# A change to a kernel

A Trainium2 kernel in raw Bass. Each change is traced through the code before it is run; then its result is given, and at the end why.

## The inputs

From the reference program:

~~~python
D_MODEL = 2048
BATCH = 1
SEQ = 128
DEPTH = 1
DEC_BATCH = 1
DEC_SEQ = 512
PAST_LEN = 128
GRID_W = 64
NA_HEADS = 8
NA_HEAD_DIM = 64
NA_WIDTH = NA_HEADS * NA_HEAD_DIM
NA_WIN_ROWS = 8
NA_WIN_COLS = 16
SG_GROUPS = 4
SG_GROUP_DIM = 128
SG_WIDTH = SG_GROUPS * SG_GROUP_DIM
SG_CHUNK = 128
RW_HEADS = 16
RW_HEAD_DIM = 64
RW_WIDTH = RW_HEADS * RW_HEAD_DIM
DECAY_LORA = 64
AAA_LORA = 64
GATE_LORA = 128
N_EXPERTS = 16
D_EXPERT = 1024
CAPACITY_FACTOR = 2
N_MOD = 6
NORM_EPS = 1e-6
GN_EPS = 64e-5
IN_COLS = 3 * NA_WIDTH + 2 * SG_WIDTH + 3 * RW_WIDTH + DECAY_LORA + AAA_LORA + GATE_LORA
kernel_name = 'hybrid_diffusion_natten_sgu_rwkv7_ec_step'
_drawn_inputs = setup_inputs
def setup_inputs(seed: int = 0) -> dict:
    key = jax.random.key(seed)
    ks = iter(jax.random.split(key, 40))
    L, D = DEPTH, D_MODEL
    def nrm(shape, scale):
        return scale * jax.random.normal(next(ks), shape, jnp.float32)
    return {
        'x_prompt': nrm((BATCH, SEQ, D), 1.0),
        'x_sample': nrm((DEC_BATCH, DEC_SEQ, D), 1.0),
        'cache_k': nrm((DEC_BATCH, L, PAST_LEN, NA_HEADS, NA_HEAD_DIM), 1.0),
        'cache_v': nrm((DEC_BATCH, L, PAST_LEN, NA_HEADS, NA_HEAD_DIM), 1.0),
        'state_wkv': nrm((DEC_BATCH, L, 2, RW_HEADS, RW_HEAD_DIM, RW_HEAD_DIM), 1.0),
        'c': nrm((DEC_BATCH, D), 1.0),
        'c_ctx': nrm((D,), 1.0),
        'w_ada': nrm((L, D, N_MOD * D), 0.5 * D ** -0.5),
        'b_ada': nrm((L, N_MOD * D), 0.02),
        'g_pre_mix': 1.0 + nrm((L, D), 0.02),
        'g_post_mix': 1.0 + nrm((L, D), 0.02),
        'g_pre_ffn': 1.0 + nrm((L, D), 0.02),
        'g_post_ffn': 1.0 + nrm((L, D), 0.02),
        'w_in': nrm((L, D, IN_COLS), D ** -0.5),
        'na_rpb': nrm((L, NA_HEADS, 2 * NA_WIN_ROWS - 1, 2 * NA_WIN_COLS - 1), 0.1),
        'sg_gain': 1.0 + nrm((L, SG_WIDTH), 0.02),
        'sg_w': nrm((L, SG_GROUPS, SG_CHUNK, SG_CHUNK), SG_CHUNK ** -0.5),
        'sg_b': 1.0 + nrm((L, SG_GROUPS, SG_CHUNK), 0.02),
        'rw_w0': jax.random.uniform(next(ks), (L, 2, RW_WIDTH), jnp.float32, -5.0, 0.0),
        'rw_w2': nrm((L, 2, DECAY_LORA, RW_WIDTH), 0.1 * DECAY_LORA ** -0.5),
        'rw_a0': nrm((L, 2, RW_WIDTH), 0.1),
        'rw_a2': nrm((L, 2, AAA_LORA, RW_WIDTH), 0.5 * AAA_LORA ** -0.5),
        'rw_g2': nrm((L, GATE_LORA, RW_WIDTH), GATE_LORA ** -0.5),
        'rw_kk': 0.85 + nrm((L, RW_WIDTH), 0.02),
        'rw_ka': 1.0 + nrm((L, RW_WIDTH), 0.02),
        'rw_rk': nrm((L, RW_HEADS, RW_HEAD_DIM), 0.1),
        'rw_ln_w': 1.0 + nrm((L, RW_WIDTH), 0.02),
        'rw_ln_b': nrm((L, RW_WIDTH), 0.02),
        'w_out': nrm((L, D, D), D ** -0.5),
        'w_router': nrm((L, D, N_EXPERTS), D ** -0.5),
        'w_gate': nrm((L, N_EXPERTS, D, D_EXPERT), D ** -0.5),
        'w_up': nrm((L, N_EXPERTS, D, D_EXPERT), D ** -0.5),
        'w_down': nrm((L, N_EXPERTS, D_EXPERT, D), D_EXPERT ** -0.5),
    }
def setup_inputs(seed=0):
    import zlib
    import numpy as np
    out = dict(_drawn_inputs(seed))
    spreads = {}
    factors = {'g_post_mix': 2.748,
     'g_post_ffn': 8.0,
     'na_rpb': 4.195,
     'sg_gain': 4.995,
     'sg_b': 3.567,
     'rw_w2': 6.546,
     'rw_kk': 3.505,
     'rw_ln_w': 4.347,
     'rw_ln_b': 8.0}
    for name, (base, spread) in spreads.items():
        noise = np.random.default_rng([zlib.crc32(name.encode()), seed]).standard_normal(out[name].shape)
        drawn = base * np.exp(spread * noise) if base else spread * noise
        out[name] = __import__('jax').numpy.asarray(drawn.astype(out[name].dtype))
    for name, factor in factors.items():
        out[name] = (out[name] * factor).astype(out[name].dtype)
    return out
~~~

## The kernel

This version passes the check below. Parts that the changes do not touch are left out, as marked.

~~~python
from contextlib import ExitStack
import numpy as np
import concourse.bass as bass
from concourse import mybir
F32 = mybir.dt.float32
ALU = mybir.AluOpType
ACT = mybir.ActivationFunctionType
AX_X = mybir.AxisListType.X
P = 128
D = 2048
KD = D // P
TP, TS = 128, 512
T = TP + TS
NT = T // P
GRID_W, NAH, DH = 64, 8, 64
NAW = NAH * DH
SGG = 4
RW = 1024
NPAIR = RW // P
CK = 64
NCK = T // CK
NCP = TP // CK
NE, DE = 16, 1024
CAPS, CAPP = 2 * TS // NE, 2 * TP // NE
NCOL = 3 * NAW + 2 * 512 + 3 * RW + 256
NAW_C = 16
NORM_EPS, GN_EPS = 1e-6, 64e-5
NEG = -1.0e30
W2 = 2 * GRID_W - 1
NR = 2 * (TS // GRID_W) - 1
ZQ, ZK, ZU, ZR, ZKC, ZV, ZX = 0, 4, 8, 12, 20, 28, 36
NZ = 38
class Chain:
    def __init__(self, eng, sem):
        self.eng, self.sem, self.n = eng, sem, 0
    def link(self, ins):
        self.n += 1
        ins.then_inc(self.sem, 1)
        self.eng.wait_ge(self.sem, self.n)
def dram_ap(ap, offset, dims):
# ... lines 41 to 50 stand in the diff
        def sem(name):
            return nc.alloc_semaphore(name)
        cond = sb("ada_cond", [2 * KD, P])
        cond_s = sb("ada_cond_silu", [2 * KD, P])
        ident = sb("ada_ident", [P, P])
        cond_t = sb("ada_cond_t", [P, 2, KD])
# ... lines 57 to 128 stand in the diff
    MR = 4
    WB = 256
    NBLK = NCOL // WB
    KINDS = "zzvzs" + "z" * 7
    H0 = 5
    ZROW = [ZQ, ZK, None, ZU, None]
    with ExitStack() as ctx:
        def sb(name, shape):
            return ctx.enter_context(nc.sbuf_tensor(name, shape, F32))
        def sem(name):
            return nc.alloc_semaphore(name)
        ident = sb("pj_ident", [P, P])
        xt = sb("pj_x", [P, 2, D])
        junk = sb("pj_junk", [P, D])
        ssq = sb("pj_ssq", [P, NT])
        rstd = sb("pj_rstd", [P, NT])
        rr = sb("pj_rr", [P, NT])
        modr = sb("pj_modr", [5 * KD, P])
# ... lines 147 to 149 left out
        ring = sb("pj_ring", [P, 2, KD, WB])
        stage = sb("pj_stage", [P, 4, 768])
        cond = sb("pj_cond", [P, 2 * KD])
# ... lines 153 to 155 left out
        ps = ctx.enter_context(nc.psum_tensor("pj_ps", [P, 8, 512], F32))
# ... lines 157 to 160 left out
        turned, h_act, h_dve = sem("pj_turned"), sem("pj_hact"), sem("pj_hdve")
# ... lines 162 to 183 left out
        def _(sp):
            for t in range(NT):
                if t >= 2:
                    sp.wait_ge(turned, 4 * (t - 1))
                sp.dma_start(xt[:, t % 2, :], x_rows(t)).then_inc(x_in[t % 2], 16)
                if t == 0:
                    sp.dma_start(ident[:], ident_d).then_inc(const_in, 16)
                    for i, (cnd, part) in enumerate(((0, 0), (0, 1), (1, 0), (1, 1))):
                        sp.dma_start(modr[i * KD:(i + 1) * KD, :],
                                     mod_d[cnd, part * D:(part + 1) * D].rearrange("(k p) -> k p", p=P)).then_inc(const_in, 16)
                    sp.dma_start(modr[4 * KD:5 * KD, :], g_pre.rearrange("o (k p) -> (o k) p", p=P)).then_inc(const_in, 16)
                    sp.dma_start(cond[:], cond_d).then_inc(const_in, 16)
                if t == 1:
                    for b in range(2):
                        sp.dma_start(ring[:, b, :, :], w_cols(b)).then_inc(w_got[b], 16)
            def load(h, half, kind):
                sp.wait_ge(col_done, 4 * h + 2 * half - 2)
                sp.dma_start(ring[:, half, :, :], w_cols(2 * h + half)).then_inc(w_got[half], 16)
# ... lines 202 to 209 left out
            sp.wait_ge(turned, 4 * NT)
            sp.wait_ge(col_done, 2 * (NBLK - 1))
            for i in range(4):
                sp.dma_start(m_tiles[i], bcast_rows(b_ada, (2 + i) * D, D, 2)).then_inc(m_bias, 16)
            for i in range(4):
                sp.wait_ge(m_rows, i + 1)
                sp.dma_start(mod_d[:, (2 + i) * D:(3 + i) * D], m_tiles[i]).then_inc(m_out, 16)
# ... lines 217 to 237 left out
        def _(act):
            for t in range(NT):
# ... lines 240 to 243 left out
                for q in (0, 2):
                    act.wait_ge(turned, 4 * t + q + 1)
                    act.wait_ge(mod_ready, 1)
                    for j in range(4):
                        k, cnd = 4 * q + j, min(t, 1)
                        a = nc.scalar.activation(hT[:, k, t * P:(t + 1) * P], ps[:, (4 * t + q) % 4, j * P:(j + 1) * P],
                                                 ACT.Identity, scale=gsc[:, cnd, k:k + 1],
                                                 bias=modt[:, 2 * cnd, k:k + 1])
# ... lines 252 to 267 left out
        def _(dve):
            ch = Chain(dve, dchain)
# ... lines 270 to 307 left out
            def accumulate(g, k):
                w = m_ring[:, (k // 2) % MR, k % 2, :]
                for cnd in range(2):
                    acc = m_acc[:, bass.ds(g, 1), cnd, :].rearrange("p o n -> p (o n)")
# ... lines 312 to 326 left out
            for i in range(4):
                dve.wait_ge(m_summed, i + 1)
                base = 4 * ((i + 1) % 2)
                nc.vector.tensor_tensor(m_tiles[i], ps[0:2, base:base + 4, :].rearrange("p b n -> p (b n)"), m_tiles[i], ALU.add).then_inc(m_rows, 1)
        @block.tensor
        def _(pe):
            pe.wait_ge(const_in, 16 * 7)
            pe.transpose(ps[:, 4, 0:5 * KD], modr[:], ident[0:5 * KD, 0:5 * KD]).then_inc(mod_turned, 1)
            for t in range(NT):
                pe.wait_ge(rs_done, 3 * t + 3)
                for q in range(4):
                    if t:
                        pe.wait_ge(h_dve if q % 2 else h_act, 2 * (t - 1) + q // 2 + 1)
                    for j in range(4):
                        k = 4 * q + j
                        mm = pe.transpose(ps[:, (4 * t + q) % 4, j * P:(j + 1) * P], xt[:, t % 2, k * P:(k + 1) * P], ident[:])
                    mm.then_inc(turned, 1)
            pe.wait_ge(h_act, 2 * NT)
            pe.wait_ge(h_dve, 2 * NT)
            def multiply(h, half, kind):
# ... lines 347 to 351 left out
                for j in range(2):
                    if kind == "z":
                        for dst, t0, t1 in ((ps[:, base + 2 * j, :], TP, T), (ps[:, base + 2 * j + 1, 0:TP], 0, TP)):
                            for k in range(KD):
                                mm = pe.matmul(dst, ring[:, half, k, j * P:(j + 1) * P], hT[:, k, t0:t1],
                                               start=(k == 0), stop=(k == KD - 1))
                    else:
                        for t, bank, c0 in (((0, 0, 0), (1, 1, 0)), ((2, 2, 0), (3, 2, WB), (4, 3, 0)))[j]:
                            for k in range(KD):
                                mm = pe.matmul(ps[:, base + bank, c0:c0 + WB], hT[:, k, t * P:(t + 1) * P], ring[:, half, k, :],
                                               start=(k == 0), stop=(k == KD - 1))
                    mm.then_inc(col_done, 1)
            over_blocks(pe, multiply)
            pe.wait_ge(picked, 1)
            pe.wait_ge(mac, 32 * NMG)
            for i in range(4):
                if i == 0:
                    pe.wait_ge(ev_act, 2 * (NBLK - 1))
                    pe.wait_ge(ev_dve, 2 * (NBLK - 1))
                elif i == 1:
                    pe.wait_ge(ev_act, 2 * NBLK)
                    pe.wait_ge(ev_dve, 2 * NBLK)
                else:
                    pe.wait_ge(m_rows, i - 1)
                for b in range(4):
                    g, c0 = (i * D + b * 512) // MC, (i * D + b * 512) % MC
                    for cnd in range(2):
# ... lines 379 to 386 stand in the diff
        def sem(name):
            return nc.alloc_semaphore(name)
        ident = sb("gk_ident", [P, P])
        vs = sb("gk_vs", [P, NT, SGG, P])
        sq = sb("gk_sq", [P, NT, SGG, P])
        gain = sb("gk_gain", [P, SGG, P])
        ws = sb("gk_ws", [P, SGG, P])
        wst = sb("gk_wst", [P, SGG, P])
        brow = sb("gk_brow", [1, SGG, P])
        ones = sb("gk_ones", [1, P])
        ss, sr, rs = sb("gk_ss", [P, NT * SGG]), sb("gk_sr", [P, NT * SGG]), sb("gk_rs", [P, NT * SGG])
# ... lines 398 to 470 stand in the diff
                for t in range(NT):
                    dst = ps[:, 4 + g, 0:P] if t == 0 else ps[:, g, (t - 1) * P:t * P]
                    pe.matmul(dst, vs[:, t, g, :], wst[:, g, :], start=True, stop=False)
                    mm = pe.matmul(dst, ones[:], brow[:, g, :], start=False, stop=True)
                    if t == 0 or t == NT - 1:
# ... lines 476 to 495 stand in the diff
            nc.vector.memset(blk[0:DH, 0:DH], 1.0)
# ... lines 497 to 527 stand in the diff
                nc.vector.tensor_tensor(ob[:, g, 0:TP], ps[:, 4 + g, 0:TP], ut[:, g, 0:TP], ALU.mult).then_inc(gated, 1)
                dve.wait_ge(mixd, 2 * g + 2)
                nc.vector.tensor_tensor(ob[:, g, TP:T], ps[:, g, :], ut[:, g, TP:T], ALU.mult).then_inc(gated, 1)
def block_attention(nc, z_d, v_d, cache_k, cache_v, ident_d, bias_d, o_d, new_k, new_v):
    GR = TS // GRID_W
    QS = DH ** -0.5
    U = NT
    NB = 4
    with ExitStack() as ctx:
        def sb(name, shape):
            return ctx.enter_context(nc.sbuf_tensor(name, shape, F32))
        def sem(name):
            return nc.alloc_semaphore(name)
        ident = sb("at_ident", [P, P])
        colmask = sb("at_colmask", [P, GRID_W])
        bias = sb("at_bias", [P, NB, TS + TP])
        qt = sb("at_qt", [P, T])
        ktile = sb("at_kt", [P, T])
# ... lines 546 to 555 left out
        ps_s = ctx.enter_context(nc.psum_tensor("at_ps_s", [P, 2, 1024], F32))
        ps_t = ctx.enter_context(nc.psum_tensor("at_ps_t", [P, 1024], F32))
        ps_o = ctx.enter_context(nc.psum_tensor("at_ps_o", [P, 2, 512], F32))
        pre_in = sem("at_pre_in")
        pair_in, pair_used, bias_ready, bias_used = (sem(f"at_{n}") for n in ("pairin", "pairused", "biasrdy", "biasused"))
        bias_in = [sem(f"at_biasin{i}") for i in range(NB)]
        kct_t, kct_r, q_ready = sem("at_kctt"), sem("at_kctr"), sem("at_qready")
        scored, maxed, negd, expd, rcd, normed, turned, ptd, pvd = (sem(f"at_{n}") for n in
# ... lines 564 to 570 left out
        def _(sp):
            def load_bias(p, n):
                sp.wait_ge(bias_used, p * 8 + n + 1)
                for r2 in range(2):
                    row = (2 * p + n // 4) * NR + (GR - 1) - 2 * (n % 4) - r2
                    sp.dma_start(bias[r2 * GRID_W:(r2 + 1) * GRID_W, n % NB, 0:TS].rearrange("c (r k) -> c r k", k=GRID_W),
                                 toep[bass.ds(row, GR)].rearrange("r c k -> c r k")).then_inc(bias_in[n % NB], 16)
            sp.dma_start(ident[:], ident_d).then_inc(pre_in, 16)
            with sp.Fori(0, NAH // 2) as p:
# ... lines 580 to 583 left out
                sp.dma_start(qt[:], z_d[bass.ds(ZQ + p, 1)].rearrange("o p t -> p (o t)")).then_inc(pair_in, 16)
                sp.dma_start(ktile[:], z_d[bass.ds(ZK + p, 1)].rearrange("o p t -> p (o t)")).then_inc(pair_in, 16)
# ... lines 586 to 590 left out
            sp.wait_ge(nk_out, 16 * (NAH // 2))
            sp.wait_ge(nv_out, 16 * (NAH // 2))
            sp.wait_ge(o_out, 16 * (NAH // 2))
        @block.gpsimd
        def _(pool):
# ... lines 596 to 600 left out
            for r2 in range(2):
                rows = slice(r2 * GRID_W, (r2 + 1) * GRID_W)
# ... lines 603 to 609 left out
            pool.sem_inc(bias_used, NB)
            with pool.Fori(0, NAH // 2) as p:
                for n in range(8):
                    pool.wait_ge(bias_in[n % NB], p * 64 + (n // NB + 1) * 32)
# ... lines 614 to 628 left out
        def _(pe):
            pe.wait_ge(pre_in, 16)
            with pe.Fori(0, NAH // 2) as p:
# ... lines 632 to 637 left out
                def scores(u):
# ... lines 639 to 641 left out
                    if tile == 0:
                        mm = pe.matmul(ps_s[:, s, 512:512 + TP], qpad[:, hh, 0:TP], ktile[:, 0:TP], start=True, stop=True)
                    else:
                        pe.matmul(ps_s[:, s, 0:512], qpad[:, hh, tile * P:(tile + 1) * P], ktile[:, TP:T], start=True, stop=True)
                        mm = pe.matmul(ps_s[:, s, 512:512 + P], qpad[:, hh, tile * P:(tile + 1) * P], kct[:], start=True, stop=True)
                    mm.then_inc(scored, 1)
                def values(u):
# ... lines 649 to 652 left out
                    for j in range(first, 5):
                        tr = pe.transpose(ps_t[:, j * P:(j + 1) * P], pr[:, u % 2, j * P:(j + 1) * P], ident[:])
# ... lines 655 to 661 left out
                    for j in range(first, 5):
# ... lines 663 to 668 left out
                        mm = pe.matmul(dst, vv, pt[:, u % 2, j * P:(j + 1) * P], start=(j == first), stop=(j == 4))
# ... lines 670 to 744 left out
def block_rwkv(nc, z_d, kk_d, par_d, w2, a2, state, ident_d, o_raw_d, state_out):
# ... lines 746 to 751 left out
    HEADS = (slice(0, DH), slice(DH, P))
# ... lines 753 to 778 left out
    with ExitStack() as ctx:
        def sb(name, shape):
            return ctx.enter_context(nc.sbuf_tensor("rw_" + name, shape, F32))
        def sem(name):
            return nc.alloc_semaphore("rw_" + name)
        eye, par, pp = sb("eye", [P, DH]), sb("par", [P, 72]), sb("pp", [P, 10])
# ... lines 785 to 789 left out
        rt, kt, vt, kk = sb("rt", [P, T]), sb("kt", [P, T]), sb("vt", [P, T]), sb("kk", [P, T])
# ... lines 791 to 802 left out
        tt = sb("tt", [P, 2, NCK, CK])
# ... lines 804 to 810 left out
        once_in, loads, loads_free, made = sem("once"), sem("loads"), sem("loadsfree"), sem("made")
        job, act_ev, dve_ev = sem("job"), sem("actev"), sem("dveev")
        par_ready, xwa_ready = sem("parrdy"), sem("xwardy")
# ... lines 814 to 1212 left out
        def sb(name, shape):
            return ctx.enter_context(nc.sbuf_tensor("ro_" + name, shape, F32))
        def sem(name):
            return nc.alloc_semaphore("ro_" + name)
        par, g2s, sx = sb("par", [P, 72]), sb("g2s", [P, RW]), sb("sx", [P, T])
        mean_w, sum_w, eps = sb("mean_w", [P, P]), sb("sum_w", [P, P]), sb("eps", [P, 1])
        o, rt, kt, vt = (sb(n, [P, 2, T]) for n in ("o", "r", "k", "v"))
        sq, rs, bo = (sb(n, [P, 2, T]) for n in ("sq", "rs", "bo"))
        ps = [ctx.enter_context(nc.psum_tensor(f"ro_{n}", [P, 1024], F32)) for n in ("mean", "var", "bonus", "gate")]
        once, made, sx_done, ch = sem("once"), sem("made"), sem("sx"), sem("ch")
# ... lines 1223 to 1303 left out
        def sb(name, shape):
            return ctx.enter_context(nc.sbuf_tensor("op_" + name, shape, F32))
        def sem(name):
            return nc.alloc_semaphore("op_" + name)
        ot, stage = sb("ot", [P, KD, T]), sb("stage", [P, 2, NT, WB])
        gains = sb("gains", [P, D])
        ps = ctx.enter_context(nc.psum_tensor("op_ps", [P, 8, 512], F32))
# ... lines 1311 to 1370 left out
        def sb(name, shape):
            return ctx.enter_context(nc.sbuf_tensor("mi_" + name, shape, F32))
        def sem(name):
            return nc.alloc_semaphore("mi_" + name)
        ident, wr, eps = sb("ident", [P, P]), sb("wr", [P, KD, NE]), sb("eps", [P, 1])
# ... lines 1376 to 1381 left out
        ps = ctx.enter_context(nc.psum_tensor("mi_ps", [P, 8, 512], F32))
        once, made, rows_ready = sem("once"), sem("made"), sem("rows")
        loads = (sem("load0"), sem("load1"))
        ss1, sd1, x1r, ss2, sd2, h2r, turned, h2te, routed, mxd, expd, affd, atd, ate = (sem(n) for n in
            ("ss1", "sd1", "x1", "ss2", "sd2", "h2", "turned", "h2te", "routed", "mxd", "expd", "affd", "atd", "ate"))
# ... lines 1387 to 1481 left out
def load_expert(sp, weights, ring, slot_in, e, r, n, used=None):
# ... lines 1483 to 1495 left out
def block_select(nc, afft_d, ident_d, weights, ring, slot_in, tok, gate, ffn_d):
    ROWS = CAPS + CAPP
    with ExitStack() as ctx:
        def sb(name, shape, dt=F32):
            return ctx.enter_context(nc.sbuf_tensor("se_" + name, shape, dt))
        ident, wk = sb("ident", [P, P]), sb("wk", [NE, T])
# ... lines 1502 to 1504 left out
        ps = ctx.enter_context(nc.psum_tensor("se_ps", [P, 512], F32))
        once, found, turned, done, zeroed, out = (nc.alloc_semaphore("se_" + n) for n in ("once", "found", "turned", "done", "zeroed", "out"))
# ... lines 1507 to 1541 left out
def block_experts(nc, tok, gate, h2_d, ident_d, weights, ring, slot_in, ffn_d):
    RING = len(slot_in)
    GU, DN = 16, 8
    PER = GU + DN
    M = CAPS + CAPP
    GROUPS = (slice(0, 32), slice(32, 64), slice(64, M))
    with ExitStack() as ctx:
        def sb(name, shape):
            return ctx.enter_context(nc.sbuf_tensor("ex_" + name, shape, F32))
        def sem(name):
            return nc.alloc_semaphore("ex_" + name)
        ident, gcol = sb("ident", [P, P]), sb("gcol", [M, 1])
# ... lines 1554 to 1556 left out
        ps = ctx.enter_context(nc.psum_tensor("ex_ps", [P, 8, 512], F32))
        once, slot_used = sem("once"), sem("used")
        x_in, x_turned, x_act, x_dve = sem("xin"), sem("xturned"), sem("xa"), sem("xv")
        g_ready, gu_done, silu_done, up1_done, hid_done = sem("g"), sem("gu"), sem("silu"), sem("up1"), sem("hid")
# ... lines 1561 to 1601 left out
        def _(pe):
# ... lines 1603 to 1641 left out
            def down(e, n0, it, between=None):
# ... lines 1643 to 1647 left out
                for k in range(8):
                    slot_ready(n0 + k, it)
                    w = ring[:, (n0 + k) % RING]
                    for c in range(3):
                        for rows in GROUPS:
                            pe.matmul(ps[rows, 3 + c, :], hidt[:, k, rows], w[:, c * 512:(c + 1) * 512], start=(k == 0), stop=(k == 7))
                        rows = GROUPS[c]
                        mm = pe.matmul(ps[96:96 + rows.stop - rows.start, 3 + c, :], hidt[:, k, rows], w[:, 3 * 512:4 * 512], start=(k == 0), stop=(k == 7))
# ... lines 1656 to 1724 left out
        def _(dve):
# ... lines 1726 to 1728 left out
            def hidden(e):
                nc.vector.tensor_copy(gcol[:], gate[:, bass.ds(e, 1)]).then_inc(g_ready, 1)
                dve.wait_ge(g_ready, e + 1)
                for h in range(2):
                    dve.wait_ge(silu_done, 2 * e + h + 1)
# ... lines 1734 to 1763 left out
def block_final(nc, x1_d, ffn_d, mod_d, g_post_ffn, y_prompt, y_sample):
    with ExitStack() as ctx:
        def sb(name, shape):
            return ctx.enter_context(nc.sbuf_tensor("fi_" + name, shape, F32))
        def sem(name):
            return nc.alloc_semaphore("fi_" + name)
        g2, gp = sb("g2", [P, 2, D]), sb("gp", [P, D])
        x, f, junk, st, eps = sb("x", [P, NT, D]), sb("f", [P, NT, D]), sb("junk", [P, D]), sb("st", [P, NT, 3]), sb("eps", [P, 1])
        once, made, ss, done, out = (sem(n) for n in ("once", "made", "ss", "done", "out"))
# ... lines 1773 to 1784 left out
        def _(pool):
            pool.dma_start(gp[:], bcast_rows(g_post_ffn, 0, D)).then_inc(once, 16)
            for cnd in range(2):
                pool.dma_start(g2[:, cnd, :], bcast_rows(mod_d, cnd * 6 * D + 5 * D, D)).then_inc(once, 16)
        @block.scalar
        def _(act):
            act.wait_ge(made, 1)
            for t in range(NT):
                act.wait_ge(loads[t], 32)
                nc.scalar.activation(junk[:], f[:, t, :], ACT.Square, accum_out=st[:, t, 0:1]).then_inc(ss, 1)
                act.wait_ge(ss, 2 * t + 1)
                nc.scalar.activation(st[:, t, 1:2], st[:, t, 0:1], ACT.Sqrt, scale=1.0 / D, bias=eps[:]).then_inc(ss, 1)
        @block.vector
        def _(dve):
            link = Chain(dve, nc.alloc_semaphore("fi_ch")).link
            nc.vector.memset(eps[:], NORM_EPS).then_inc(made, 1)
            dve.wait_ge(once, 48)
            for cnd in range(2):
                last = nc.vector.tensor_tensor(g2[:, cnd, :], g2[:, cnd, :], gp[:], ALU.mult)
            link(last)
            for t in range(NT):
                dve.wait_ge(ss, 2 * t + 2)
                link(nc.vector.reciprocal(st[:, t, 2:3], st[:, t, 1:2]))
                link(nc.vector.scalar_tensor_tensor(f[:, t, :], f[:, t, :], st[:, t, 2:3], g2[:, min(t, 1), :], ALU.mult, ALU.mult))
                nc.vector.tensor_tensor(x[:, t, :], x[:, t, :], f[:, t, :], ALU.add).then_inc(done, 1)
def trunk(nc, a, s):
    with nc.cleanup_on_exit():
# ... lines 1812 to 1828 stand in the diff
    states = "a b d h v k -> (a b d) h v k"
    block_rwkv(nc, s["z"], s["kk"], s["par"], a["rw_w2"], a["rw_a2"], a["state_wkv"].rearrange(states), s["ident"],
               s["o_raw"], a["new_state_wkv"].rearrange(states))
def trunk_experts(nc, a, s):
    with ExitStack() as ctx:
        consts = ctx.enter_context(nc.sbuf_tensor("mix_consts", [P, 2, 3, D], F32))
        with nc.sbuf_tensor("w_out_ring", [P, 2, KD, 512], F32) as w_ring:
            w_got = [nc.alloc_semaphore(f"w_out_got{i}") for i in range(2)]
            block_rwkv_output(nc, s["z"], s["o_raw"], s["par"], a["rw_g2"], a["w_out"], w_ring, w_got, s["o"])
            block_output_projection(nc, s["o"], a["w_out"], w_ring, w_got, s["mod"], a["g_post_mix"], a["g_pre_ffn"], consts, s["mixed"])
        block_middle(nc, a["x_prompt"], a["x_sample"], s["mixed"], consts, a["w_router"],
                     s["ident"], s["x1"], s["h2"], s["afft"])
    with ExitStack() as ctx:
        ring = ctx.enter_context(nc.sbuf_tensor("experts_ring", [P, 12, 2048], F32))
        tok = ctx.enter_context(nc.sbuf_tensor("experts_tok", [CAPS + CAPP, NE], mybir.dt.uint32))
        gate = ctx.enter_context(nc.sbuf_tensor("experts_gate", [CAPS + CAPP, NE], F32))
        slot_in = [nc.alloc_semaphore(f"experts_slot{i}") for i in range(12)]
        weights = (a["w_gate"], a["w_up"], a["w_down"])
        block_select(nc, s["afft"], s["ident"], weights, ring, slot_in, tok, gate, s["ffn"])
        block_experts(nc, tok, gate, s["h2"], s["ident"], weights, ring, slot_in, s["ffn"])
    block_final(nc, s["x1"], s["ffn"], s["mod"], a["g_post_ffn"], a["y_prompt"], a["y_sample"])
_INS = ["x_prompt", "x_sample", "cache_k", "cache_v", "state_wkv", "c", "c_ctx", "w_ada", "b_ada", "g_pre_mix", "g_post_mix",
        "g_pre_ffn", "g_post_ffn", "w_in", "na_rpb", "sg_gain", "sg_w", "sg_b", "rw_w0", "rw_w2", "rw_a0", "rw_a2", "rw_g2",
        "rw_kk", "rw_ka", "rw_rk", "rw_ln_w", "rw_ln_b", "w_out", "w_router", "w_gate", "w_up", "w_down"]
_OUTS = [("y_prompt", (1, TP, D)), ("y_sample", (1, TS, D)), ("new_cache_k", (1, 1, TP, NAH, DH)),
         ("new_cache_v", (1, 1, TP, NAH, DH)), ("new_state_wkv", (1, 1, 2, 16, DH, DH))]
_SCRATCH = [("mod", (2, 6 * D)), ("cond", (P, 2 * KD)), ("ident", (P, P)), ("z", (NZ, P, T)), ("v", (NT, P, NAW)), ("vs", (NT, P, 512)),
            ("bias", (NAH * 15, GRID_W * (2 * GRID_W - 1))), ("par", (P, 72)), ("kk", (NPAIR, P, T)), ("o", (KD, P, T)),
            ("o_raw", (NPAIR, P, T)), ("mixed", (NT, P, D)), ("x1", (NT, P, D)), ("h2", (NT, P, D)), ("afft", (NE, T)), ("ffn", (NT, P, D))]
# ... lines 1858 to 1872 left out
~~~

## The check

Each version is built for the chip and then run in the instruction-level simulator with its race detector on. The run must end, and the outputs must be finite and agree with the reference within bounds. A version can fail by a data race, a semaphore race, a deadlock, NaN or inf, wrong values, a read of memory that it has not written, or a refusal by the build. The simulator fills memory that was never written with NaN and refuses most reads of bytes that still belong to an earlier tile.

## Change 1, to the kernel above

~~~diff
--- before.py
+++ after.py
@@ -41,10 +41,11 @@
     return bass.AP(tensor=ap.tensor, offset=ap.offset + offset, ap=[list(d) for d in dims])
 def bcast_rows(ap, offset, n, rows=P):
     return dram_ap(ap, offset, [[0, rows], [1, n]])
-def block_modulation(nc, c, c_ctx, w_ada, b_ada, mod_d, cond_d, ident_d):
-    G, NB = 1, 8
+def block_modulation(nc, c, c_ctx, w_ada, b_ada, vectors, rpb, mod_d, cond_d, ident_d, bias_d, par_d):
+    NB, TILES = 8, 4
     GC = NB * 512
     RING = 4
+    NV = sum(v_rows for _, v_rows in vectors)
     with ExitStack() as ctx:
         def sb(name, shape):
             return ctx.enter_context(nc.sbuf_tensor(name, shape, F32))
@@ -57,72 +58,82 @@
         ring = sb("ada_ring", [P, RING, GC])
         bias = sb("ada_bias", [2, GC])
         rows = sb("ada_rows", [2, GC])
-        acc = ctx.enter_context(nc.psum_tensor("ada_acc", [P, NB, 512], F32))
+        vrow, par, table = sb("ada_vrow", [NV, P]), sb("ada_par", [P, NV]), sb("ada_table", [NAH * NR, W2])
+        acc = ctx.enter_context(nc.psum_tensor("ada_acc", [P, NB // TILES, 512], F32))
+        turn = ctx.enter_context(nc.psum_tensor("ada_turn", [P, 512], F32))
         cond_in, bias_in, ident_made, ident_out = (sem(n) for n in ("ada_cond_in", "ada_bias_in", "ada_id", "ada_id_out"))
         silu_done, cond_turned, cond_ready = sem("ada_silu"), sem("ada_turned"), sem("ada_condready")
         w_in = [sem(f"ada_w{i}") for i in range(RING)]
         k_used, rows_ready, rows_out = (sem(n) for n in ("ada_kused", "ada_rows_rdy", "ada_out"))
+        filled, rpb_in, table_out, vec_in, par_turned, par_ready = (sem("ada_" + n) for n in ("filled", "rpbin", "tabout", "vecin", "parturned", "parrdy"))
         block = ctx.enter_context(nc.Block())
         @block.sync
         def _(sp):
             sp.dma_start(cond[0:KD, :], c_ctx.rearrange("(k p) -> k p", p=P)).then_inc(cond_in, 16)
             sp.dma_start(cond[KD:2 * KD, :], c.rearrange("o (k p) -> (o k) p", p=P)).then_inc(cond_in, 16)
-            for n in range(G * KD):
-                g, k = n // KD, n % KD
-                if n >= RING:
-                    sp.wait_ge(k_used, n - RING + 1)
-                sp.dma_start(ring[:, n % RING, :], w_ada[0, k * P:(k + 1) * P, g * GC:(g + 1) * GC]).then_inc(w_in[n % RING], 16)
+            for k in range(KD):
+                if k >= RING:
+                    sp.wait_ge(k_used, k - RING + 1)
+                sp.dma_start(ring[:, k % RING, :], w_ada[0, k * P:(k + 1) * P, 0:GC]).then_inc(w_in[k % RING], 16)
         @block.gpsimd
         def _(pool):
+            nc.gpsimd.memset(table[:], NEG).then_inc(filled, 1)
             nc.gpsimd.memset(ident[:], 0.0).then_inc(ident_made, 1)
             pool.wait_ge(ident_made, 1)
             nc.gpsimd.affine_select(out=ident[:], in_=ident[:], compare_op=ALU.not_equal, fill=1.0, base=0,
                                     pattern=[[-1, P]], channel_multiplier=1).then_inc(ident_made, 1)
             pool.wait_ge(ident_made, 2)
             pool.dma_start(ident_d, ident[:]).then_inc(ident_out, 16)
+            pool.wait_ge(filled, 1)
+            pool.dma_start(table[:, GRID_W - NAW_C:GRID_W + NAW_C - 1], rpb[0].rearrange("h r c -> (h r) c")).then_inc(rpb_in, 16)
+            pool.wait_ge(rpb_in, 16)
+            pool.dma_start(bias_d.rearrange("r (c w) -> r c w", w=W2),
+                           table[:].unsqueeze(1).to_broadcast([NAH * NR, GRID_W, W2])).then_inc(table_out, 16)
             pool.wait_ge(ident_out, 16)
+            pool.wait_ge(table_out, 16)
         @block.scalar
         def _(act):
-            for g in range(G):
-                if g:
-                    act.wait_ge(rows_ready, g)
-                act.dma_start(bias[:], bcast_rows(b_ada, g * GC, GC, 2)).then_inc(bias_in, 16)
-                if g == 0:
-                    act.wait_ge(cond_in, 32)
-                    nc.scalar.activation(cond_s[:], cond[:], ACT.Silu).then_inc(silu_done, 1)
-                act.wait_ge(rows_ready, g + 1)
-                act.dma_start(mod_d[:, g * GC:(g + 1) * GC], rows[:]).then_inc(rows_out, 16)
+            r = 0
+            for v, n in vectors:
+                act.dma_start(vrow[r:r + n, :], v).then_inc(vec_in, 16)
+                r += n
+            act.dma_start(bias[:], bcast_rows(b_ada, 0, GC, 2)).then_inc(bias_in, 16)
+            act.wait_ge(cond_in, 32)
+            nc.scalar.activation(cond_s[:], cond[:], ACT.Silu).then_inc(silu_done, 1)
             act.wait_ge(cond_ready, 1)
             act.dma_start(cond_d, cond_t[:].rearrange("p c k -> p (c k)")).then_inc(rows_out, 16)
-            act.wait_ge(rows_out, 16 * (G + 1))
+            act.wait_ge(par_ready, 1)
+            act.dma_start(par_d, par[:]).then_inc(rows_out, 16)
+            act.wait_ge(rows_ready, 1)
+            act.dma_start(mod_d[:, 0:GC], rows[:]).then_inc(rows_out, 16)
+            act.wait_ge(rows_out, 48)
         @block.tensor
         def _(pe):
             pe.wait_ge(silu_done, 1)
             pe.wait_ge(ident_made, 2)
-            pe.transpose(acc[:, 0, 0:2 * KD], cond_s[:], ident[0:2 * KD, 0:2 * KD]).then_inc(cond_turned, 1)
+            pe.transpose(turn[:, 0:2 * KD], cond_s[:], ident[0:2 * KD, 0:2 * KD]).then_inc(cond_turned, 1)
             pe.wait_ge(cond_ready, 1)
-            for n in range(G * KD):
-                g, k = n // KD, n % KD
-                pe.wait_ge(w_in[n % RING], 16 * (n // RING + 1))
-                if k == 0 and g:
-                    pe.wait_ge(rows_ready, g)
+            pe.wait_ge(vec_in, 16 * len(vectors))
+            pe.transpose(turn[:, 2 * KD:2 * KD + NV], vrow[:], ident[0:NV, 0:NV]).then_inc(par_turned, 1)
+            for k in range(KD):
+                pe.wait_ge(w_in[k % RING], 16 * (k // RING + 1))
                 for b in range(NB):
-                    mm = pe.matmul(acc[0:2, b, :], cond_t[:, :, k], ring[:, n % RING, b * 512:(b + 1) * 512],
-                                   start=(k == 0), stop=(k == KD - 1))
+                    mm = pe.matmul(acc[32 * (b % TILES):32 * (b % TILES) + 2, b // TILES, :], cond_t[:, :, k],
+                                   ring[:, k % RING, b * 512:(b + 1) * 512], start=(k == 0), stop=(k == KD - 1))
                 mm.then_inc(k_used, 1)
         @block.vector
         def _(dve):
             dve.wait_ge(cond_turned, 1)
-            nc.vector.tensor_copy(cond_t[:].rearrange("p c k -> p (c k)"), acc[:, 0, 0:2 * KD]).then_inc(cond_ready, 1)
-            for g in range(G):
-                dve.wait_ge(k_used, KD * (g + 1))
-                dve.wait_ge(bias_in, 16 * (g + 1))
-                if g:
-                    dve.wait_ge(rows_out, 16 * g)
-                for b in range(NB):
-                    tt = nc.vector.tensor_tensor(rows[:, b * 512:(b + 1) * 512], acc[0:2, b, :],
-                                                 bias[:, b * 512:(b + 1) * 512], ALU.add)
-                tt.then_inc(rows_ready, 1)
+            nc.vector.tensor_copy(cond_t[:].rearrange("p c k -> p (c k)"), turn[:, 0:2 * KD]).then_inc(cond_ready, 1)
+            dve.wait_ge(par_turned, 1)
+            nc.vector.tensor_copy(par[:], turn[:, 2 * KD:2 * KD + NV]).then_inc(par_ready, 1)
+            dve.wait_ge(k_used, KD)
+            dve.wait_ge(bias_in, 16)
+            for b in range(NB):
+                r = 32 * (b % TILES)
+                tt = nc.vector.tensor_tensor(rows[:, b * 512:(b + 1) * 512], acc[r:r + 2, b // TILES, :],
+                                             bias[:, b * 512:(b + 1) * 512], ALU.add)
+            tt.then_inc(rows_ready, 1)
 def block_projection(nc, x_prompt, x_sample, g_pre, w_in, w_ada, b_ada, cond_d, mod_d, ident_d, z_d, v_d, vs_d):
     MC, MG0 = 1024, 3
     NMG = 4 * D // MC
@@ -379,8 +390,8 @@
                         mm = pe.matmul(ps[0:2, 4 * ((i + 1) % 2) + b, :], pick[:, cnd, :], m_acc[:, g, cnd, c0:c0 + 512],
                                        start=(cnd == 0), stop=(cnd == 1))
                 mm.then_inc(m_summed, 1)
-def block_gating_and_keys(nc, z_d, vs_d, sg_gain, sg_w, sg_b, vectors, rpb, ident_d, bias_d, par_d, kk_d, o_d):
-    NV = sum(v_rows for _, v_rows in vectors)
+def block_gating_and_keys(nc, z_d, vs_d, sg_gain, sg_w, sg_b, ident_d, par_d, kk_d, o_d):
+    PB = 4
     with ExitStack() as ctx:
         def sb(name, shape):
             return ctx.enter_context(nc.sbuf_tensor(name, shape, F32))
@@ -398,73 +409,62 @@
         eps = sb("gk_eps", [P, 2])
         ut = sb("gk_ut", [P, SGG, T])
         ob = sb("gk_ob", [P, SGG, T])
-        vrow = sb("gk_vrow", [NV, P])
-        par = sb("gk_par", [P, NV])
+        par = sb("gk_par", [P, 72])
         blk = sb("gk_blk", [P, P])
         kt = sb("gk_kt", [P, NPAIR, T])
-        k2 = sb("gk_k2", [P, 2, T])
-        nrm = sb("gk_nrm", [P, 2, T])
+        k2 = sb("gk_k2", [P, PB, T])
+        nrm = sb("gk_nrm", [P, NPAIR, T])
         ps = ctx.enter_context(nc.psum_tensor("gk_ps", [P, 8, 512], F32))
+        par_in = sem("gk_parin")
         small_in, vs_in, ut_in, k_in = sem("gk_small"), sem("gk_vsin"), sem("gk_utin"), sem("gk_kin")
         made, made_eps = sem("gk_made"), sem("gk_mdeps")
         turned, copied, dch = sem("gk_turned"), sem("gk_copied"), sem("gk_dch")
         ssd, srd, vnd, mixd, gated = sem("gk_ssd"), sem("gk_srd"), sem("gk_vnd"), sem("gk_mix"), sem("gk_gated")
-        kkd, sqd, sumd, sqrtd, kkn = sem("gk_kkd"), sem("gk_sqd"), sem("gk_sumd"), sem("gk_sqrtd"), sem("gk_kkn")
+        kkd, sqd, sumd, logd, expd, kkn = (sem("gk_" + n) for n in ("kkd", "sqd", "sumd", "logd", "expd", "kkn"))
         out = sem("gk_out")
-        table = sb("gk_table", [NAH * NR, W2])
-        filled, rpb_in, table_out = sem("gk_filled"), sem("gk_rpbin"), sem("gk_tabout")
         block = ctx.enter_context(nc.Block())
         @block.sync
         def _(sp):
+            sp.dma_start(par[:], par_d).then_inc(par_in, 16)
+            for p in range(0, NPAIR, PB):
+                sp.dma_start(kt[:, p:p + PB, :], z_d[ZKC + p:ZKC + p + PB].rearrange("g p t -> p g t")).then_inc(k_in, 16)
+            sp.dma_start(vs[:].rearrange("p t g c -> p t (g c)"), vs_d.rearrange("t p c -> p t c")).then_inc(vs_in, 16)
             sp.dma_start(ident[:], ident_d).then_inc(small_in, 16)
-            r = 0
-            for v, n in vectors:
-                sp.dma_start(vrow[r:r + n, :], v).then_inc(small_in, 16)
-                r += n
             sp.dma_start(ws[:], sg_w[0].rearrange("g p q -> p g q")).then_inc(small_in, 16)
             sp.dma_start(brow[:], sg_b).then_inc(small_in, 16)
             sp.dma_start(gain[:].rearrange("p g c -> p (g c)"), bcast_rows(sg_gain, 0, 512)).then_inc(small_in, 16)
-            sp.dma_start(vs[:].rearrange("p t g c -> p t (g c)"), vs_d.rearrange("t p c -> p t c")).then_inc(vs_in, 16)
             sp.dma_start(ut[:], z_d[ZU:ZU + SGG].rearrange("g p t -> p g t")).then_inc(ut_in, 16)
-            sp.dma_start(kt[:], z_d[ZKC:ZKC + NPAIR].rearrange("g p t -> p g t")).then_inc(k_in, 16)
-            sp.wait_ge(copied, 1)
-            sp.dma_start(par_d, par[:]).then_inc(out, 16)
-            sp.wait_ge(gated, 2 * SGG)
-            sp.dma_start(o_d[4:4 + SGG].rearrange("g p t -> p g t"), ob[:]).then_inc(out, 16)
             for p in range(NPAIR):
                 sp.wait_ge(kkn, p + 1)
                 sp.dma_start(kk_d[p], kt[:, p, :]).then_inc(out, 16)
-            sp.wait_ge(out, 16 * (2 + NPAIR))
+            sp.wait_ge(gated, 2 * SGG)
+            sp.dma_start(o_d[4:4 + SGG].rearrange("g p t -> p g t"), ob[:]).then_inc(out, 16)
+            sp.wait_ge(out, 16 * (1 + NPAIR))
         @block.gpsimd
         def _(pool):
             nc.gpsimd.memset(ones[:], 1.0)
             nc.gpsimd.memset(eps[:, 0:1], NORM_EPS)
             nc.gpsimd.memset(eps[:, 1:2], 1e-12).then_inc(made, 1)
-            nc.gpsimd.memset(table[:], NEG).then_inc(filled, 1)
-            pool.wait_ge(filled, 1)
-            pool.dma_start(table[:, GRID_W - NAW_C:GRID_W + NAW_C - 1], rpb[0].rearrange("h r c -> (h r) c")).then_inc(rpb_in, 16)
-            pool.wait_ge(rpb_in, 16)
-            pool.dma_start(bias_d.rearrange("r (c w) -> r c w", w=W2),
-                           table[:].unsqueeze(1).to_broadcast([NAH * NR, GRID_W, W2])).then_inc(table_out, 16)
-            pool.wait_ge(table_out, 16)
         @block.tensor
         def _(pe):
-            pe.wait_ge(small_in, 16 * (4 + len(vectors)))
-            pe.transpose(ps[:, 0, 0:NV], vrow[:], ident[0:NV, 0:NV]).then_inc(turned, 1)
+            pe.wait_ge(made, 2)
+            def sums(p0):
+                for p in range(p0, p0 + PB):
+                    pe.wait_ge(sqd, p + 1)
+                    b = 2 * (p % PB)
+                    if p >= PB:
+                        pe.wait_ge(logd, p - PB + 1)
+                    pe.matmul(ps[:, b, :], blk[:], k2[:, p % PB, 0:512], start=True, stop=True)
+                    pe.matmul(ps[:, b + 1, 0:T - 512], blk[:], k2[:, p % PB, 512:T], start=True, stop=True).then_inc(sumd, 1)
+            sums(0)
+            sums(PB)
+            pe.wait_ge(logd, NPAIR)
+            pe.wait_ge(small_in, 64)
             for g in range(SGG):
-                tr = pe.transpose(ps[:, 1, g * P:(g + 1) * P], ws[:, g, :], ident[:])
+                tr = pe.transpose(ps[:, 0, g * P:(g + 1) * P], ws[:, g, :], ident[:])
             tr.then_inc(turned, 1)
-            pe.wait_ge(made, 2)
-            for p in range(NPAIR):
-                pe.wait_ge(sqd, p + 1)
-                b = 2 + 2 * (p % 3)
-                if p >= 3:
-                    pe.wait_ge(sqrtd, p - 2)
-                pe.matmul(ps[:, b, :], blk[:], k2[:, p % 2, TP:T], start=True, stop=True)
-                pe.matmul(ps[:, b + 1, 0:TP], blk[:], k2[:, p % 2, 0:TP], start=True, stop=True).then_inc(sumd, 1)
+            pe.wait_ge(copied, 1)
             pe.wait_ge(vnd, 1)
-            pe.wait_ge(copied, 2)
-            pe.wait_ge(sqrtd, NPAIR)
             for g in range(SGG):
                 if g >= 4:
                     pe.wait_ge(gated, 2 * (g - 3))
@@ -476,20 +476,26 @@
                         mm.then_inc(mixd, 1)
         @block.scalar
         def _(act):
+            act.wait_ge(made, 2)
+            def flat(p):
+                b = 2 * (p % PB)
+                return ps[:, b:b + 2, :].rearrange("p b n -> p (b n)")[:, 0:T]
+            for p0 in range(0, NPAIR, PB):
+                for p in range(p0, p0 + PB):
+                    act.wait_ge(kkd, p + 1)
+                    if p >= PB:
+                        act.wait_ge(sumd, p - PB + 1)
+                    nc.scalar.activation(k2[:, p % PB, :], kt[:, p, :], ACT.Square).then_inc(sqd, 1)
+                for p in range(p0, p0 + PB):
+                    act.wait_ge(sumd, p + 1)
+                    nc.scalar.activation(nrm[:, p, :], flat(p), ACT.Ln, bias=eps[:, 1:2]).then_inc(logd, 1)
+                for p in range(p0, p0 + PB):
+                    act.wait_ge(logd, p + 1)
+                    nc.scalar.activation(nrm[:, p, :], nrm[:, p, :], ACT.Exp, scale=-0.5).then_inc(expd, 1)
             act.wait_ge(ssd, 1)
-            act.wait_ge(made, 2)
-            nc.scalar.activation(sr[:], ss[:], ACT.Sqrt, scale=1.0 / P, bias=eps[:, 0:1]).then_inc(srd, 1)
-            for p in range(NPAIR):
-                act.wait_ge(kkd, p + 1)
-                if p >= 2:
-                    act.wait_ge(sumd, p - 1)
-                nc.scalar.activation(k2[:, p % 2, :], kt[:, p, :], ACT.Square).then_inc(sqd, 1)
-                act.wait_ge(sumd, p + 1)
-                b = 2 + 2 * (p % 3)
-                if p >= 2:
-                    act.wait_ge(kkn, p - 1)
-                nc.scalar.activation(nrm[:, p % 2, TP:T], ps[:, b, :], ACT.Sqrt, bias=eps[:, 1:2])
-                nc.scalar.activation(nrm[:, p % 2, 0:TP], ps[:, b + 1, 0:TP], ACT.Sqrt, bias=eps[:, 1:2]).then_inc(sqrtd, 1)
+            nc.scalar.activation(sr[:], ss[:], ACT.Ln, scale=1.0 / P, bias=eps[:, 0:1]).then_inc(srd, 1)
+            act.wait_ge(srd, 1)
+            nc.scalar.activation(rs[:], sr[:], ACT.Exp, scale=-0.5).then_inc(srd, 1)
         @block.vector
         def _(dve):
             ch = Chain(dve, dch)
@@ -497,31 +503,27 @@
             nc.vector.memset(blk[0:DH, DH:P], 0.0)
             nc.vector.memset(blk[DH:P, 0:DH], 0.0)
             nc.vector.memset(blk[DH:P, DH:P], 1.0).then_inc(made, 1)
-            dve.wait_ge(turned, 1)
-            nc.vector.tensor_copy(par[:], ps[:, 0, 0:NV]).then_inc(copied, 1)
-            dve.wait_ge(turned, 2)
-            nc.vector.tensor_copy(wst[:].rearrange("p g c -> p (g c)"), ps[:, 1, :]).then_inc(copied, 1)
-            dve.wait_ge(copied, 1)
-            dve.wait_ge(k_in, 16)
+            dve.wait_ge(par_in, 16)
             for p in range(NPAIR):
+                if p % PB == 0:
+                    dve.wait_ge(k_in, 16 * (p // PB + 1))
                 nc.vector.tensor_scalar(kt[:, p, :], kt[:, p, :], par[:, p:p + 1], None, ALU.mult).then_inc(kkd, 1)
             dve.wait_ge(vs_in, 16)
             ch.link(nc.vector.tensor_tensor(sq[:], vs[:], vs[:], ALU.mult))
             nc.vector.tensor_reduce(ss[:], sq[:].rearrange("p t g c -> p (t g) c"), AX_X, ALU.add).then_inc(ssd, 1)
+            dve.wait_ge(small_in, 64)
+            for t in range(NT):
+                vn = nc.vector.tensor_tensor(vs[:, t], vs[:, t], gain[:], ALU.mult)
+            ch.link(vn)
             for p in range(NPAIR):
-                dve.wait_ge(sqrtd, p + 1)
-                ch.link(nc.vector.reciprocal(nrm[:, p % 2, :], nrm[:, p % 2, :]))
+                dve.wait_ge(expd, p + 1)
                 dve.wait_ge(kkd, p + 1)
-                nc.vector.tensor_tensor(kt[:, p, :], kt[:, p, :], nrm[:, p % 2, :], ALU.mult).then_inc(kkn, 1)
-                if p == 1:
-                    dve.wait_ge(srd, 1)
-                    ch.link(nc.vector.reciprocal(rs[:], sr[:]))
-                    v3 = vs[:].rearrange("p t g c -> p (t g) c")
-                    ch.link(nc.vector.tensor_tensor(v3, v3, rs[:].unsqueeze(2).to_broadcast([P, NT * SGG, P]), ALU.mult))
-                    dve.wait_ge(small_in, 16 * (4 + len(vectors)))
-                    for t in range(NT):
-                        vn = nc.vector.tensor_tensor(vs[:, t], vs[:, t], gain[:], ALU.mult)
-                    vn.then_inc(vnd, 1)
+                nc.vector.tensor_tensor(kt[:, p, :], kt[:, p, :], nrm[:, p, :], ALU.mult).then_inc(kkn, 1)
+            dve.wait_ge(turned, 1)
+            nc.vector.tensor_copy(wst[:].rearrange("p g c -> p (g c)"), ps[:, 0, :]).then_inc(copied, 1)
+            dve.wait_ge(srd, 2)
+            v3 = vs[:].rearrange("p t g c -> p (t g) c")
+            nc.vector.tensor_tensor(v3, v3, rs[:].unsqueeze(2).to_broadcast([P, NT * SGG, P]), ALU.mult).then_inc(vnd, 1)
             dve.wait_ge(ut_in, 16)
             for g in range(SGG):
                 dve.wait_ge(mixd, 2 * g + 1)
@@ -1812,17 +1814,16 @@
         trunk_mixers(nc, a, s)
     trunk_experts(nc, a, s)
 def trunk_mixers(nc, a, s):
-    block_modulation(nc, a["c"], a["c_ctx"], a["w_ada"], a["b_ada"], s["mod"], s["cond"], s["ident"])
-    block_projection(nc, a["x_prompt"], a["x_sample"], a["g_pre_mix"], a["w_in"], a["w_ada"], a["b_ada"], s["cond"], s["mod"], s["ident"],
-                     s["z"], s["v"], s["vs"])
     def channel_rows(ap):
         if ap.shape[-1] == DH:
             return ap.rearrange("a (k two) d -> (a k) (two d)", two=2)
         return ap.rearrange("a (k p) -> (a k) p" if len(ap.shape) == 2 else "a b (k p) -> (a b k) p", p=P)
     vectors = [(channel_rows(a[n]), NPAIR * (2 if n in ("rw_w0", "rw_a0") else 1))
                for n in ("rw_kk", "rw_ka", "rw_rk", "rw_ln_w", "rw_ln_b", "rw_w0", "rw_a0")]
-    block_gating_and_keys(nc, s["z"], s["vs"], a["sg_gain"], a["sg_w"], a["sg_b"], vectors, a["na_rpb"], s["ident"], s["bias"], s["par"],
-                          s["kk"], s["o"])
+    block_modulation(nc, a["c"], a["c_ctx"], a["w_ada"], a["b_ada"], vectors, a["na_rpb"], s["mod"], s["cond"], s["ident"], s["bias"], s["par"])
+    block_projection(nc, a["x_prompt"], a["x_sample"], a["g_pre_mix"], a["w_in"], a["w_ada"], a["b_ada"], s["cond"], s["mod"], s["ident"],
+                     s["z"], s["v"], s["vs"])
+    block_gating_and_keys(nc, s["z"], s["vs"], a["sg_gain"], a["sg_w"], a["sg_b"], s["ident"], s["par"], s["kk"], s["o"])
     flat = "a b c h d -> (a b c) (h d)"
     block_attention(nc, s["z"], s["v"], a["cache_k"].rearrange(flat), a["cache_v"].rearrange(flat), s["ident"],
                     s["bias"], s["o"], a["new_cache_k"].rearrange(flat), a["new_cache_v"].rearrange(flat))
~~~

### Trace

1. Hunks in order.
- `block_modulation` head: new arguments, `NV` = 8·5 + 16·2 = 72; new `vrow` [72,128], `par` [128,72], `table` [120,127]; `acc` shrinks to [P,2,512]; new PSUM `turn`; six new semaphores.
- Its queues: pool builds the bias table; act loads `vrow`, stores `cond_d`, `par_d`, `mod_d` on `rows_out`; pe adds a transpose and writes `acc` at partitions 0/32/64/96; dve copies `par` and adds from those partitions.
- `block_gating_and_keys` buffers: `PB` = 4, `k2` [P,4,T], `nrm` [P,8,T], semaphores `par_in`, `logd`, `expd`.
- Its sp: `par` comes from DRAM, the `kt` load is split into two DMAs on `k_in`, `out` total becomes 144.
- Its pe, act, dve: sums first in banks 0 to 7, Sqrt and reciprocal replaced by Ln and Exp, reordered `vs` scaling.
- `trunk_mixers`: `vectors` and `rpb` move to the first block.

2. Pool queue in modulation. `table` is written by `memset(table[:], NEG).then_inc(filled, 1)`, and the rpb DMA follows `wait_ge(filled, 1)`. Columns are 48:79, 31 wide, which equals 2·16−1. Rows are NAH·NR = 8·15 = 120, matching the scratch `bias`. The broadcast store follows `wait_ge(rpb_in, 16)`, and the queue ends on `wait_ge(table_out, 16)`. Each of these semaphores carries one DMA.

3. PSUM `turn`, one bank. Can the second transpose (columns 32:104) collide with the dve copy of columns 0:32? pe runs `wait_ge(cond_ready, 1)` first, and `cond_ready` is attached to that copy. The copy of `par` follows `wait_ge(par_turned, 1)`, and pe writes `turn` no more. `vec_in` is waited at 16·7 = 112, the full count of seven DMAs, so all 72 rows of `vrow` are written.

4. Accumulation in `acc`. b = 0 gives partitions 0:2, bank 0; b = 3 gives 96:98, bank 0; b = 4 gives 0:2, bank 1; b = 7 gives 96:98, bank 1. All eight have `start=True` at k = 0. Does one start clear another's bits? The Trainium skill, PSUM — Partial Sum Buffer, states that the cleared region is the bank on the written quadrants only, and that groups in different quadrants of one bank are independent. The eight (bank, quadrant) pairs are distinct. Outputs start at multiples of 32, which is a legal column tile, and all use the same K = 128 rows. `k_used` is attached to the last matmul of each k, and dve waits for 16.

5. The dve add reads `acc[r:r+2]` from PSUM at r = 32, 64, 96, reads `bias` from SBUF at partition 0 and writes `rows` at partition 0. The compiler check described for `tensor_tensor` compares the start partitions of SBUF inputs, and only one input is in SBUF. Whether the builder adds its own check across PSUM and SBUF, the Trainium skill does not say; this remains a small build risk. `rows_out` gets three DMAs and one wait at 48. The ring counts are those of G = 1: k = 15 waits `k_used` ≥ 12 on sp and `w_in[3]` ≥ 64 on pe.

6. `par_d`: written in modulation behind `wait_ge(par_ready, 1)`, completed by `rows_out` = 48 before that block ends, and read two blocks later into `par`, behind `wait_ge(par_in, 16)` with one DMA. The shape 72 agrees.

7. `k_in`. The sp loop `for p in range(0, NPAIR, PB)` runs for p = 0 and p = 4. It issues `kt[:, 0:4, :]` and then `kt[:, 4:8, :]`, each with `then_inc(k_in, 16)`, with no wait between them. dve runs `wait_ge(k_in, 16 * (p // PB + 1))`: 16 at p = 0, 32 at p = 4. Does 16 prove that the first DMA has landed? Both are in flight together, each 128 × 4 × 640 × 4 B = 1.25 MiB over 16 engines. The Trainium skill, DMA: Bandwidth & Descriptors, states that each engine posts its own +1, that completion is not first-in first-out per issuing engine, and that with two DMAs sharing a semaphore the lower threshold can be filled by the later DMA's early completions. So 16 can be, for example, 12 from the first and 4 from the second. The `tensor_scalar` on `kt[:, 0, :]` then reads and rewrites bytes that the first DMA may still be writing. The preceding `wait_ge(par_in, 16)` concerns an earlier DMA on another semaphore and says nothing of `kt`. The old code had one DMA and one wait at 16. The wait at 16 is one that different increments can meet; the wait at 32 is the full count and is sound.

8. Sums, assuming the loads are right. p = 0: banks 0 and 1; p = 3: banks 6 and 7; p = 4: banks 0 and 1 again after `wait_ge(logd, 1)`; p = 7 waits `logd` ≥ 4. `flat(p)` reads columns 0:640, that is 512 of bank b and 128 of bank b+1, which are exactly the written ones. Square for p = 4 overwrites `k2[:, 0]` after `wait_ge(sumd, 1)`. For a cycle: pe at p = 4 needs `sqd` 5 and `logd` 1; act issues Ln 0 to 3 before Square 4, and these need `sumd` ≤ 4 only. No deadlock arises.

9. Ln and Exp. `nrm[:, p]` has its own slot, Exp follows `wait_ge(logd, p + 1)`, and dve reads after `wait_ge(expd, p + 1)`. That also orders dve's rewrite of `kt[:, p]` after Square p, through `sqd`, `sumd` and `logd`. exp(−0.5·ln(s + 1e-12)) equals the old reciprocal square root, and the argument is positive, so the result is finite. `srd` goes 1 then 2, and dve waits for 2. `eps` is covered by `wait_ge(made, 2)`, the total of both increments.

10. Gating. The `ws` transposes into bank 0 follow `wait_ge(logd, 8)` and `wait_ge(small_in, 64)`, four DMAs at full count. The mixing matmuls follow `copied` 1 and `vnd` 1, so bank 0 has been read out. The gain product rewrites `vs` after the linked square, and the scalings commute since `ss` comes from unscaled `vs`. The final `v3` product follows the linked gain product. `out` totals 8 + 1 DMAs = 144. Removed with the old blocks were `copied`, `sqrtd` and `kkn` waits: the `kkn` slot wait on act is made unnecessary by the eight `nrm` slots, and the others are replaced, those on `sqrtd` by waits on `logd` and `expd`.

11. Space. Per partition: `vs`, `sq`, `ut`, `ob`, `k2` 10 KiB each, `kt` and `nrm` 20 KiB each, about 98 KiB with the small tiles, far below the limit.

12. Weighing. The shifted-partition add of step 5 is a possible build refusal with no printed line or stated rule against it. The `k_in` wait of step 7 is ambiguous by construction, on every schedule, since both increments are outstanding when the wait at 16 is reached. It is met at the start of the gating block, before any wrong value could appear. It might be reported as a data race on `kt`, but the ambiguous wait comes first. The forecast is a semaphore race on `gk_kin`.

Verdict before the run: it fails with a semaphore race (chance of passing: 6 in 100).

### Result

The version failed with a semaphore race.

~~~text
SemaphoreRace: DVE (I-2570) waits for semaphore $156 gk_kin >= 16, which can be met by SP (I-2392) (incremented it to 16) and also by SP (I-2393) (incremented it to 32): on hardware the wait may pass after either.
~~~

## Trying a fix

Step 7 found this fault. SP (I-2392) and SP (I-2393) are the two `kt` loads, both in flight on `gk_kin`, and DVE (I-2570) is the p = 0 wait at 16. Each load needs its own semaphore; waiting for 32 at once would undo the split.

~~~diff
--- before.py
+++ after.py
@@ -417,5 +417,6 @@
         ps = ctx.enter_context(nc.psum_tensor("gk_ps", [P, 8, 512], F32))
         par_in = sem("gk_parin")
-        small_in, vs_in, ut_in, k_in = sem("gk_small"), sem("gk_vsin"), sem("gk_utin"), sem("gk_kin")
+        small_in, vs_in, ut_in = sem("gk_small"), sem("gk_vsin"), sem("gk_utin")
+        k_in = [sem(f"gk_kin{i}") for i in range(NPAIR // PB)]
         made, made_eps = sem("gk_made"), sem("gk_mdeps")
         turned, copied, dch = sem("gk_turned"), sem("gk_copied"), sem("gk_dch")
@@ -428,5 +429,5 @@
             sp.dma_start(par[:], par_d).then_inc(par_in, 16)
             for p in range(0, NPAIR, PB):
-                sp.dma_start(kt[:, p:p + PB, :], z_d[ZKC + p:ZKC + p + PB].rearrange("g p t -> p g t")).then_inc(k_in, 16)
+                sp.dma_start(kt[:, p:p + PB, :], z_d[ZKC + p:ZKC + p + PB].rearrange("g p t -> p g t")).then_inc(k_in[p // PB], 16)
             sp.dma_start(vs[:].rearrange("p t g c -> p t (g c)"), vs_d.rearrange("t p c -> p t c")).then_inc(vs_in, 16)
             sp.dma_start(ident[:], ident_d).then_inc(small_in, 16)
@@ -507,5 +508,5 @@
             for p in range(NPAIR):
                 if p % PB == 0:
-                    dve.wait_ge(k_in, 16 * (p // PB + 1))
+                    dve.wait_ge(k_in[p // PB], 16)
                 nc.vector.tensor_scalar(kt[:, p, :], kt[:, p, :], par[:, p:p + 1], None, ALU.mult).then_inc(kkd, 1)
             dve.wait_ge(vs_in, 16)
~~~

`k_in[0]` and `k_in[1]` each receive one load and have one wait at its full 16, so neither wait can be met by the other load. The patch adds one semaphore; the total against the 256 on the core, of which some are reserved, cannot be counted from the printed lines, but one more is unlikely to exceed the limit. The other DMA waits of this block are at full counts. What remains is a later fault hidden by the stop, such as values through `ACT.Ln` and `ACT.Exp`; a pass is expected. Chance of passing: 91 in 100.

The patched version passed the check.

The run confirms that the patch clears the race and that nothing hidden behind it fails the check, the `Ln` and `Exp` values included; it was not run on a chip. The patch cures the fault and gives up nothing of the change: the two loads still overlap, and the first four `tensor_scalar` products still wait for the first half only. No other printed wait of this block needs mending.

## Why change 1 failed

The rule comes from the page that step 7 cites: each DMA engine posts its own +1, so the early completions of a later DMA can fill a threshold below the total on a shared semaphore. Before the change, one DMA on `k_in` and one wait at its full 16 protected these lines.

A chip is exposed too: that page reports stale partitions on trn2 from this pattern, so the `tensor_scalar` on `kt[:, 0, :]` can scale bytes that have not landed (not run on a chip).

The trace in hindsight. The forecast was right, and step 7 decided it by the real cause. Three small slips do not touch the verdict. Step 2 says that each of its semaphores carries one DMA, but `filled` is raised by a memset, by 1. Step 11 gives about 98 KiB, but the small tiles, with `brow` and `ones` counted, come to 10 KiB and the total to about 100 KiB. Step 12 says that both increments are outstanding whenever the wait at 16 is reached. Either load may already have landed by then, or may not yet have been issued; the wait is ambiguous because nothing orders the second load's increments after it or after those of the first load. The doubt of step 5, a refusal of the add that reads `acc[r:r + 2, b // TILES, :]` at partitions 32, 64 and 96, is settled for the build, since this version built and reached the simulator, and the patched version passed with that add in it. The first run also settles step 12's doubt between a data race on `kt` and the ambiguous wait. Step 6 took the ordering between blocks, from the `par_d` store to its later load, as given by the block end; no printed line shows that mechanism, though the patched version passed with it.

To carry over. When one load is split into several DMAs so that compute can start on the first part, check every wait below the total count: unless the later part's increments are ordered after that wait or after the increments that it counts, a threshold below the total on a shared semaphore does not prove that a given part has landed. Without such an order, a part that is waited for by itself needs its own semaphore; a wait for the full total is sound on a shared one.
